# A change to a kernel

A Trainium2 kernel in raw Bass. Each change is traced through the code before it is run; then its result is given, and at the end why.

## The inputs

From the reference program:

~~~python
D_MODEL = 1024
BATCH = 1
SEQ = 1024
DEPTH = 1
CHUNK = 64
S5_WIDTH = 512
S5_GROUP = 16
S5_GROUPS = S5_WIDTH // S5_GROUP
S5_STATE = 64
CONV_WIDTH = 512
CONV_K = 3
ATTN_HEADS = 8
HEAD_DIM = 64
ATTN_WIDTH = ATTN_HEADS * HEAD_DIM
Q_BLOCK = 128
N_BRANCH = 3
MIX_WIDTH = S5_WIDTH + CONV_WIDTH + ATTN_WIDTH
D_FF = 4 * D_MODEL
IN_WIDTH = S5_WIDTH + 3 * CONV_WIDTH + 3 * ATTN_WIDTH + ATTN_HEADS + N_BRANCH * D_MODEL
EPS = 1e-6
NEG_INF = -1e30
N_HEADS = 4
MIX_W = N_HEADS * HEAD_DIM
N_BRANCH_2 = 4
ATT_LEFT_CHUNKS = 8
ATT_BAND = (ATT_LEFT_CHUNKS + 1) * CHUNK
REL_MAX = 256
REL_SIZE = REL_MAX + CHUNK
NEG_BIG = -1e30
HG_BLOCK = 16
LOG_FLOOR = 1e-30
GM_BLOCK = 128
GM_GROUPS = N_HEADS
GM_GROUP_W = MIX_W // GM_GROUPS
CONV_W = 4
LRU_C = 8.0
FFN_HIDDEN = ((8 * D_MODEL // 3 + 255) // 256) * 256
IN_SIZES = [MIX_W] * 11 + [N_BRANCH_2 * D_MODEL]
IN_COLS = sum(IN_SIZES)
_first_inputs = second_inputs
_narrow_inputs = second_inputs
def setup_inputs(seed=0):
    out = dict(first_inputs(seed))
    for name, value in second_inputs(seed + 1).items():
        if name != "x":
            out[name + "_2"] = value
    return out
def setup_inputs(seed=0):
    import zlib
    import numpy as np
    out = dict(_drawn_inputs(seed))
    spreads = {}
    factors = {'b_gate': 8.0,
     's5_a_re': 8.0,
     's5_b_re': 3.307,
     's5_b_im': 3.329,
     's5_c_re': 3.293,
     's5_c_im': 3.295}
    for name, (base, spread) in spreads.items():
        noise = np.random.default_rng([zlib.crc32(name.encode()), seed]).standard_normal(out[name].shape)
        drawn = base * np.exp(spread * noise) if base else spread * noise
        out[name] = __import__('jax').numpy.asarray(drawn.astype(out[name].dtype))
    for name, factor in factors.items():
        out[name] = (out[name] * factor).astype(out[name].dtype)
    return out
~~~

## The kernel

This version passes the check below. Parts that the changes do not touch are left out, as marked.

~~~python
import math
from contextlib import ExitStack, contextmanager
import numpy as np
import concourse.bass as bass
from concourse import mybir
from concourse.alu_op_type import AluOpType as ALU
P = 128
L = 1024
D = 1024
KT = D // P
HALF = 512
HD = 64
EPS = 1e-6
S5_G, S5_P, S5_H = 32, 64, 16
PAIRS = S5_G // 2
T = 8
CH = L // T
FOX_HEADS = 8
# ... lines 19 to 25 left out
LEVELS = 7
# ... lines 27 to 32 left out
AQ, AK, AV, BQ, BF, BI, BG, CU, CV, DX, DG, GATE2 = 0, 2, 4, 6, 8, 10, 12, 14, 16, 18, 20, 22
# ... lines 34 to 39 left out
VEC = {}
for _name, _n in VEC_NAMES:
    VEC[_name] = sum(VEC[m][1] for m in VEC), _n
NVEC = sum(n for _, n in VEC_NAMES)
COUNTERS = []
class Lane:
    def __init__(self, engine, sem, start):
        self.engine, self.sem = engine, sem
# ... lines 48 to 51 left out
        engine.sem_inc(sem, start)
    def after(self, *marks):
        for m in marks:
            if m is not None:
                self.engine.wait_ge(m[0], m[1])
        return self.engine
    def then(self, *marks):
        return self.after((self.sem, self.n), *marks)
    def mark(self, instruction):
        instruction.then_inc(self.sem, self.unit)
        self.n = self.n + self.unit
        self.here += self.unit
        return (self.sem, self.n)
    def last(self):
        return (self.sem, self.n)
    def turn_ago(self, mark):
        return (self.sem, mark[1] - self.per)
class Count(Lane):
    def __init__(self, sem, unit=16):
        self.sem, self.unit = sem, unit
# ... lines 72 to 74 left out
def loop(nc, turns, per):
    start = {c: c.n for c in per}
    fixed = {c: c.n for c in COUNTERS if c not in per}
    with nc.Fori(0, turns) as i:
# ... lines 79 to 81 left out
        assert all(c.here == per[c] for c in per), [(c.sem.name, c.here) for c in per]
        assert all(c.n is fixed[c] for c in fixed), [c.sem.name for c in fixed if c.n is not fixed[c]]
    for c in per:
        c.n, c.per = start[c] + turns * per[c], 0
# ... lines 86 to 89 left out
def _build(nc, ctx, t, out):
    def sb(at, name, shape, dt=F32):
        return at.enter_context(nc.sbuf_tensor(name, shape, dt))
    def sem(name):
        return ctx.enter_context(nc.semaphore(name))
    def scratch(name, shape):
        return nc.dram_tensor(name, shape, F32, kind="Internal").ap()
    proj1, proj2 = scratch("proj1", (N1 + 1, P, L)), scratch("proj2", (N2 + 1, P, L))
    mixed1 = scratch("mixed1", (12, P, L))
    mixed2 = scratch("mixed2", (8, P, L))
# ... lines 100 to 103 left out
    V = Lane(nc.vector, sem("vector"), 1024)
    A = Lane(nc.scalar, sem("scalar"), 1024)
    G = Lane(nc.gpsimd, sem("gpsimd"), 1024)
    PE = Lane(nc.tensor, sem("tensor"), 1024)
    load = Count(sem("load"))
    store = Count(sem("store"))
    loads = [Count(sem(f"load{n}")) for n in range(2)]
    stores = [Count(sem(f"store{n}")) for n in range(2)]
    outs = [Count(sem(f"out{n}")) for n in range(2)]
    SP = nc.sync
    background = []
    class Woven:
        def __init__(self, tiles, n_tiles, points):
            self.tiles, self.n_tiles, self.points = tiles, n_tiles, points
            self.done = self.passed = 0
        def __enter__(self):
            background.append(self)
            return self
        def point(self, n):
            self.passed += n
            self.upto(self.n_tiles * self.passed // self.points)
        def upto(self, n):
            while self.done < min(n, self.n_tiles):
                next(self.tiles)
                self.done += 1
        def __exit__(self, *failed):
            if not failed[0]:
                if self.passed != self.points: print("passed", self.passed, self.points)
                self.upto(self.n_tiles)
                for _ in self.tiles:
                    raise AssertionError("tiles left over")
            background.pop()
# ... lines 136 to 149 stand in the diff
    vec = sb(ctx, "vec", [P, NVEC])
    ident = sb(ctx, "ident", [P, P])
# ... lines 152 to 154 left out
    wide = ctx.enter_context(nc.psum_tensor("wide", [P, L], F32))
    bank = [ctx.enter_context(nc.psum_tensor(f"bank{i}", [P, HALF], F32)) for i in (6, 7)]
    act_hi = sb(ctx, "act_hi", [P, KT, L], F32R)
    act_lo = sb(ctx, "act_lo", [P, KT, L], F32R)
    rs = sb(ctx, "rs", [P, L])
    def col(name, i):
        at = VEC[name][0]
# ... lines 162 to 164 left out
    G.mark(G.then().affine_select(out=ident[:], in_=ident[:], compare_op=ALU.not_equal, fill=1.0, base=0,
                                  pattern=[[-1, P]], channel_multiplier=1))
    G.mark(G.then().memset(causal[:], 0.0))
    G.mark(G.then().affine_select(out=causal[:], in_=causal[:], compare_op=ALU.is_ge, fill=-1e30, base=0,
                                  pattern=[[-1, P]], channel_multiplier=1))
    G.mark(G.then().memset(ones[:], 1.0))
    s_raw = [sem("raw0"), sem("raw1")]
    s_whi = sem("whi")
    s_split = sem("split")
    s_mm = sem("mm")
    for s, e in ((s_whi, nc.scalar), (s_split, nc.gpsimd), (s_mm, nc.tensor)):
        e.sem_inc(s, 2)
    used = {"units": 0, "blocks": 0}
    def split_unit(b, slot, fills):
# ... lines 179 to 182 left out
        nc.gpsimd.tensor_tensor(wlo[:, slot, :], raw[:, slot, :], whi[:, slot, :].bitcast(F32),
                                ALU.subtract).then_inc(s_split, 1)
# ... lines 185 to 191 left out
    def products(i, base, per_turn, n_out, tiles, rhs, evict):
        packed = n_out * tiles == 8 * per_turn
        for o in range(n_out):
            at = (used["blocks"] + o) % 2
            reads, out_pair = pair_read[at], pair[at]
            for k in range(tiles):
                n = o * tiles + k if packed else 8 * o + k
                w, slot = n % 8, (base + n // 8) % 2
                b = i * per_turn + (base + n // 8)
                if w == 0:
                    split_unit(b + 1, 1 - slot, i * (per_turn // 2) + ((base + n // 8 + 1) // 2 + 1))
                    fetch_unit(b + 3, 1 - slot)
                    nc.tensor.wait_ge(s_split, b + 3)
                if k == 0:
                    nc.tensor.wait_ge(reads.sem, reads.n)
                hi, lo = rhs(o, k)
                w_hi, w_lo = (x[:, slot, w * P:(w + 1) * P] for x in (whi, wlo))
                for n_pass, (wt, a) in enumerate(((w_hi, hi), (w_hi, lo), (w_lo, hi))):
                    for h in range(2):
                        last = nc.tensor.matmul(out_pair[:, h * HALF:(h + 1) * HALF], wt, a[:, h * HALF:(h + 1) * HALF],
                                                start=k == 0 and n_pass == 0, stop=k == tiles - 1 and n_pass == 2)
                if w == 7 or (not packed and k == tiles - 1):
                    last.then_inc(s_mm, 1)
# ... lines 215 to 224 stand in the diff
                pass
        else:
            assert per_turn % 2 == 0 and n_out % 2 == 0
            per = dict(per or {})
            per.update({c: n_out // 2 for c in pair_read})
            with loop(nc, turns, per) as i:
                for _ in products(i, used["units"], per_turn, n_out, tiles, rhs, evict):
                    pass
        advance(turns * per_turn, turns * n_out)
# ... lines 234 to 236 left out
            self.tiles = products(0, used["units"], 2, 2, KT, act_rhs, lambda *a: self.evict(*a))
        def tile(self, mark):
            PE.after(mark)
            next(self.tiles)
# ... lines 241 to 246 left out
    def advance(units, blocks):
        used["units"] += units
        used["blocks"] += blocks
    pair_read = [Count(sem(f"pair_read{n}"), 1) for n in range(2)]
    for c in pair_read:
        nc.vector.sem_inc(c.sem, 1)
        c.n = 1
    def act_rhs(o, k):
        return act_hi[:, k, :], act_lo[:, k, :]
# ... lines 256 to 259 left out
        done = []
# ... lines 261 to 274 left out
    def norm_start(x_dram, gain, name, ahead):
        with ExitStack() as at:
            x, sq = sb(at, name + "x", [P, KT, L]), sb(at, name + "s", [P, 2, L])
            arrived = []
            for k in range(KT):
                if k > 1:
                    SP.wait_ge(*arrived[k - 2])
                arrived.append(loads[k % 2].mark(SP.dma_start(x[:, k, :], x_dram[k])))
# ... lines 283 to 293 stand in the diff
        split = V.mark(V.after(a).scalar_tensor_tensor(act_lo[:, k, :], x, g, act_hi[:, k, :].bitcast(F32),
                                                       ALU.mult, ALU.subtract))
# ... lines 296 to 302 left out
    def bridge(y, squares, x_dram, gain, out_dram, next_gain, name, ahead=None):
        barrier()
        with ExitStack() as at:
            x, r = sb(at, name + "x", [P, 4, L]), sb(at, name + "r", [P, L])
            sq = sb(at, name + "s", [P, 2, L])
            scaled, added, split, stored = [], [], [], []
            def fetch(k):
                if k > 3 and next_gain:
                    SP.wait_ge(*split[k - 4])
                    SP.wait_ge(*done[k - 4])
                return loads[k % 2].mark(SP.dma_start(x[:, k % 4, :], x_dram[k]))
            done = []
            arrived = [fetch(0), fetch(1)]
            for h in range(2):
                part = slice(h * HALF, (h + 1) * HALF)
                m = PE.mark(nc.tensor.matmul(wide[:, part], ones[:], squares[:, part], start=True, stop=True))
                y_scale = inv_sqrt(r[:, part], wide[:, part], 1.0 / D, m)
# ... lines 320 to 323 left out
            for k in range(KT):
                xk = x[:, k % 4, :]
                if k < KT - 1:
                    scale(k + 1)
# ... lines 328 to 335 stand in the diff
                if k + 2 < KT:
                    arrived.append(fetch(k + 2))
# ... lines 338 to 345 stand in the diff
    def to_dram(dst, row, buf, gate=None, n=2, first=0):
        def evict(i, o, psum, ready, read):
            slot = o % 2
            stored = outs[slot].last()
            done = read(V.after(ready, stored).tensor_tensor(buf[:, slot, :], psum[:], rs[:], ALU.mult))
            if gate is not None:
                bias = vec[:, bass.ds(i * n + (VEC[gate][0] + first + o), 1)] if gate else 0.0
                done = A.mark(A.after(done).activation(buf[:, slot, :], buf[:, slot, :], ACT.Sigmoid, bias=bias))
            SP.wait_ge(*done)
            outs[slot].mark(SP.dma_start(dst[i * n + (row + o)], buf[:, slot, :]))
        return evict
# ... lines 357 to 367 left out
    def transposes(dst, src, n, width, src_mark, rows=P, free=None, between=None):
        done = free
# ... lines 370 to 390 left out
        def tile(i):
            arrived = loads[0].last()
            def w(tap):
                return vec[:, bass.ds(i + (VEC["conv_w"][0] + tap * 4), 1)]
            V.mark(V.after(arrived).tensor_tensor(xin[:], gc[:], xin[:], ALU.mult))
            V.mark(V.then(stores[1].last()).tensor_scalar(y[:], xin[:], w(2), None, ALU.mult))
            for back in (1, 2):
                V.mark(V.then().scalar_tensor_tensor(y[:, back:], xin[:, :L - back], w(2 - back), y[:, back:],
                                                     ALU.mult, ALU.add))
            v = V.mark(V.then().tensor_tensor(y[:], y[:], gb[:], ALU.mult))
            SP.wait_ge(*v)
            stores[1].mark(SP.dma_start(mixed1[i + 4], y[:]))
        return fetch, tile
    def attention(heads, in_turn, tiles, src, rows, mixed, row0, head_bias, add_bias, name, per, woven, extra=None):
        barrier()
        halves = src.rearrange("b (h p) n -> (b h) p n", h=2)
        out_h = mixed.rearrange("b (h p) n -> (b h) p n", h=2)
        with ExitStack() as at:
# ... lines 409 to 416 left out
            def head(i, aside=None):
# ... lines 418 to 444 left out
                for n, (q0, k0, k1) in enumerate(tiles):
# ... lines 446 to 458 left out
                    if pend:
# ... lines 460 to 467 stand in the diff
                for n in range(L // P):
                    last = nc.tensor.matmul(wide[0:HD, n * P:(n + 1) * P], ot[:, n, :], ident[:], start=True, stop=True)
# ... lines 470 to 479 left out
            barrier()
    def fox_logs():
        barrier()
        n_log = L * FOX_HEADS // P
        with ExitStack() as at:
# ... lines 485 to 503 left out
            barrier()
# ... lines 505 to 516 left out
    def band(woven):
        with ExitStack() as outer:
            edge = sb(outer, "bd_edge", [P, BAND])
            barrier()
# ... lines 521 to 523 left out
            barrier()
# ... lines 525 to 537 left out
    def s5(w):
        barrier()
        RE, IM = 0, 1
        with ExitStack() as keep:
# ... lines 542 to 545 left out
            with ExitStack() as at:
# ... lines 547 to 550 left out
                tmp = sb(at, "s5_tmp", [P, 2, PAIRS, S5_H])
                dg = sb(at, "s5_dg", [S5_H, S5_G])
                load.mark(SP.dma_start(bb[:, 0:2, :, :], t["s5_b"]))
                load.mark(SP.dma_start(cc[:], t["s5_c"]))
# ... lines 555 to 561 stand in the diff
                        return V.mark(V.then().tensor_scalar(o, x, s1, None, op))
# ... lines 563 to 657 left out
                for j in range(T):
# ... lines 659 to 667 stand in the diff
                x = [[sb(at, f"s5_x{c}", [P, PAIRS, CH]) for c in "ri"], [wl[:, :, c, :] for c in range(2)]]
                for o in outs:
                    SP.wait_ge(*o.last())
                for n in range(4):
                    s = n % 2
                    SP.wait_ge(*stores[s].last())
# ... lines 674 to 677 left out
                for s in stores:
                    SP.wait_ge(*s.last())
# ... lines 680 to 685 stand in the diff
                        point()
                        PE.after(got, read)
# ... lines 688 to 696 left out
                for n in range(LEVELS):
# ... lines 698 to 702 left out
                    for half in range(2):
                        p0, p1 = half * 8, half * 8 + 8
                        ar, ai = (scan[:, n, c, p0:p1].unsqueeze(2).to_broadcast([P, 8, w]) for c in range(2))
# ... lines 706 to 713 stand in the diff
                            V.mark(V.then().tensor_tensor(new[c][:, p0:p1, sh:], old[c][:, p0:p1, sh:],
                                                          t0[:, :, 0:w], ALU.add))
                state = x[LEVELS % 2]
                scanned = V.last()
# ... lines 718 to 724 stand in the diff
                            row, o, ps = S5_P * g, (pr - p0) * CH, bank[g]
# ... lines 726 to 737 left out
                SP.wait_ge(*read)
                s5_y_v = s5_y.rearrange("(c g h) j m -> c j h g m", c=2, h=S5_H)
                for c in range(2):
                    for j in range(T):
# ... lines 742 to 747 stand in the diff
                w_here = load.mark(SP.dma_start(glu[:], t["glu"].rearrange("n p k -> p n k")))
# ... lines 749 to 756 stand in the diff
                    PE.after(a, w_here, read)
# ... lines 758 to 760 left out
                    ready = PE.mark(last)
                    read = A.mark(A.after(ready).activation(gates[s], wide[:], ACT.Sigmoid))
                    v = V.mark(V.after(read, stores[s].last()).tensor_tensor(
                        u[:, s, :].rearrange("p (m j) -> p j m", j=T), z[s].rearrange("p (j m) -> p j m", j=T),
                        gates[s].rearrange("p (j m) -> p j m", j=T), ALU.mult))
# ... lines 766 to 825 stand in the diff
                act(kf[:], f[:], ACT.Sigmoid, scale=-1.0)
# ... lines 827 to 832 left out
                act(t0[:], t0[:], ACT.Ln)
# ... lines 834 to 855 stand in the diff
                            last = nc.tensor.matmul(ps[:, m * P:(m + 1) * P],
# ... lines 857 to 874 stand in the diff
                act(t1[:], t1[:], ACT.Exp)
                act(e[:], b[:], ACT.Exp)
# ... lines 877 to 884 stand in the diff
                        last = nc.tensor.matmul(bank[1][h * HD:(h + 1) * HD, n * HD:(n + 1) * HD],
                                                kt[:, n, h * HD:(h + 1) * HD], vt[:, n, h * HD:(h + 1) * HD],
# ... lines 887 to 896 stand in the diff
                        row = slice(h * HD, (h + 1) * HD)
# ... lines 898 to 900 left out
                                                start=False, stop=True)
# ... lines 902 to 918 stand in the diff
        barrier()
        NT = L // P
        with ExitStack() as at:
# ... lines 922 to 928 left out
            for g in range(4):
                got = load.mark(SP.dma_start(b[(g % 2) * HD:(g % 2 + 1) * HD, g // 2, :],
                                             t["gm_b"][g].partition_broadcast(HD)))
            causal_w = G.mark(G.after(got).affine_select(out=w[:], in_=w[:], compare_op=ALU.is_ge, fill=0.0, base=0,
# ... lines 933 to 941 stand in the diff
            vt_ready = None
# ... lines 943 to 945 left out
            for k in range(2):
                for n in range(NT):
                    for g in range(2):
                        last = nc.tensor.matmul(wide[g * HD:(g + 1) * HD, n * P:(n + 1) * P],
# ... lines 950 to 957 stand in the diff
                PE.after(o)
# ... lines 959 to 961 left out
            barrier()
    def lru():
        barrier()
        with ExitStack() as at:
            x, gate, xc, r, ig, la, m = (sb(at, "lr_" + n, [P, L]) for n in ("x", "g", "xc", "r", "i", "la", "m"))
            wa, wx = sb(at, "lr_wa", [P, 2, P]), sb(at, "lr_wx", [P, 2, P])
# ... lines 968 to 975 stand in the diff
            log1p(sp[:, 0, :], (sp[:, 1, :], sp[:, 2, :]), a)
# ... lines 977 to 979 left out
            for k in range(2):
# ... lines 981 to 987 left out
                for back in (1, 2, 3):
                    V.mark(V.then().scalar_tensor_tensor(xc[:, back:], x[:, :L - back], col("lru_cw", (3 - back) * 2 + k),
                                                         xc[:, back:], ALU.mult, ALU.add))
# ... lines 991 to 1004 stand in the diff
                V.mark(V.then(a).tensor_tensor(m[:], r[:], r[:], ALU.mult))
# ... lines 1006 to 1016 left out
            barrier()
    def merge(mixed, proj, gate_row, branches, name):
        tiles = 12 // branches if branches == 3 else 2
        blocks = 4 if branches == 3 else 2
        units = branches * tiles * blocks // 8
        n_in = branches * tiles
        barrier()
        with ExitStack() as at:
            mh, ml = sb(at, name + "h", [P, n_in, L], F32R), sb(at, name + "l", [P, n_in, L], F32R)
            split = []
            for n in range(n_in):
                x = (act_hi if n < KT else act_lo)[:, n % KT, :].bitcast(F32)
                if n > 1:
# ... lines 1030 to 1036 stand in the diff
                n = (o % branches) * tiles + k
                if o < branches:
                    PE.after(split[n])
# ... lines 1040 to 1049 stand in the diff
                gate_in[br].mark(SP.dma_start(gates[:, br, :], proj[i * blocks + (gate_row + 8 * br + block + 1)]))
                if br == branches - 1:
# ... lines 1052 to 1058 left out
            for br in range(branches):
                SP.wait_ge(*gate_in[br].last())
            barrier()
    gate_in = [Count(sem(f"gate_in{n}")) for n in range(4)]
    def mix_out(x_dram, gain, out_dram, next_gain, name, ahead_turns):
# ... lines 1064 to 1073 stand in the diff
    def mlp(ahead, x_dram, gain, out_dram, next_gain, groups, gated, name, ahead_turns=0):
        with ExitStack() as at:
            acc, sq, squares = (sb(at, name + n, w) for n, w in (("acc", [P, KT, L]), ("q", [P, L]), ("ss", [P, L])))
            G.mark(G.then().memset(squares[:], 0.0))
            with ExitStack() as inner:
                hh, hl = sb(inner, name + "hh", [P, 8, L], F32R), sb(inner, name + "hl", [P, 8, L], F32R)
# ... lines 1080 to 1097 left out
                for n, tiles in enumerate(groups):
                    turns, hidden = (tiles, evict_swiglu) if gated else (tiles // 2, evict_relu2)
                    per = {A: 2, V: 2 if gated else 4}
                    if n == 0:
# ... lines 1102 to 1108 stand in the diff
                        if n == 0:
                            done = read(V.after(ready).tensor_copy(dst, psum[:]))
                        else:
# ... lines 1112 to 1118 stand in the diff
            ahead = Ahead(ahead_turns) if ahead_turns else None
            bridge(acc, squares, x_dram, gain, out_dram, next_gain, name, ahead)
            return ahead
    x_in = t["x"]
    SP.wait_ge(*load.last())
# ... lines 1124 to 1126 left out
    with ExitStack() as at:
        buf = sb(at, "p1", [P, 2, L])
        rows = [F_] + [U_ + n for n in range(4)] + [Q_ + n for n in range(12)] + [X_ + n for n in range(12)]
# ... lines 1130 to 1136 stand in the diff
        barrier()
        gates = to_dram(proj1, GATE1, buf, gate="b_gate", n=6)
# ... lines 1139 to 1141 left out
        barrier()
    merge(mixed1, proj1, GATE1, 3, "m1")
    ahead = mix_out(x_in, "g_post_mix", x1, "g_pre_mlp", "o1", 4)
# ... lines 1145 to 1150 stand in the diff
        rest = to_dram(proj2, BQ, buf, n=8)
# ... lines 1152 to 1166 stand in the diff
    mlp(ahead, x3, "norm_ffn_post", out, None, (8, 8, 6), True, "f2")
    for s, n in ((0, (used["units"] + 4) // 2), (1, (used["units"] + 3) // 2)):
        SP.wait_ge(s_raw[s], 16 * n)
    barrier()
# ... lines 1171 to 1181 left out
    parts = [_tiles(f), w[U_:X_], w[Q_:F_], w[X_:Q_], _tiles(w_in[:, n_f + FOX_HEADS:])]
# ... lines 1183 to 1196 left out
    tiles = np.concatenate([p.reshape(-1, P, P) for p in parts] + [np.zeros((3 * 8, P, P), np.float32)])
# ... lines 1198 to 1215 left out
        m, k, _ = blocks.shape
# ... lines 1217 to 1250 left out
~~~

## The check

Each version is built for the chip and then run in the instruction-level simulator with its race detector on. The run must end, and the outputs must be finite and agree with the reference within bounds. A version can fail by a data race, a semaphore race, a deadlock, NaN or inf, wrong values, a read of memory that it has not written, or a refusal by the build. The simulator fills memory that was never written with NaN and refuses most reads of bytes that still belong to an earlier tile. The race detector takes semaphore waits and drains, with what follows from them, as order. Queue order serves between TensorE's matmuls and transposes, except in the row-tile case below; on another engine it does not order a compute instruction's write after an earlier compute instruction's read, whatever the distance. It also counts as data races, when nothing orders them, two engines on one PSUM bank and 32-partition quadrant, reads included; two matmuls from different row tiles of one tiling mode into one bank and quadrant; and two Pool instructions in which different Q7 cores both read or both write the same 16 partitions, the cores being counted from each operand's start partition. A wait on an engine's compute instruction covers its earlier compute instructions. Most reads of SBUF or PSUM bytes last written under another tensor's name are refused, padding included.

## Change 1, to the kernel above

~~~diff
--- before.py
+++ after.py
@@ -136,14 +136,13 @@
     def point(n=1):
         for b in background:
             b.point(n)
-    def barrier(but=None):
+    def barrier():
         marks = [x.last() for x in (V, A, G, PE, load, store, *loads, *stores)]
         if not background:
             marks += [x.last() for x in (*pair_read, *outs)] + [(s_mm, used["units"] + 2)]
-        for e in (nc.vector, nc.scalar, nc.gpsimd, nc.tensor, nc.sync):
+        for e in (nc.vector, nc.scalar, nc.gpsimd, nc.sync):
             for s, n in marks:
-                if e is not but:
-                    e.wait_ge(s, n)
+                e.wait_ge(s, n)
     raw = sb(ctx, "w_raw", [P, 2, KT * P])
     whi = sb(ctx, "w_hi", [P, 2, KT * P], F32R)
     wlo = sb(ctx, "w_lo", [P, 2, KT * P], F32R)
@@ -215,10 +214,8 @@
                     ready = (s_mm, b + 3)
                 elif k == tiles - 1:
                     ready = PE.mark(last)
-                if k < tiles - 1:
-                    yield
+                yield
             evict(i, o, out_pair, ready, reads.mark)
-            yield
     def stage(turns, per_turn, n_out, tiles, rhs, evict, per=None):
         if turns == 1:
             for _ in products(0, used["units"], per_turn, n_out, tiles, rhs, evict):
@@ -283,11 +280,9 @@
             done = []
             for k in range(KT):
                 split = scaled_split(x[:, k, :], gain, k, arrived[k], sq, done)
-                if k < KT - 1:
-                    ahead(k, split)
+                ahead(k, split)
             inv_sqrt(rs[:], wide[:], 1.0 / D, done[-1])
-            barrier(but=nc.tensor)
-            PE.after(V.last())
+            barrier()
     def scaled_split(x, gain, k, mark, sq, done):
         g = col(gain, k)
         a = A.mark(A.after(mark).activation(act_hi[:, k, :], x, ACT.Copy, scale=g))
@@ -328,8 +323,7 @@
                 added.append(G.mark(G.after(scaled[k], arrived[k]).tensor_tensor(xk, xk, y[:, k, :], ALU.add)))
                 if next_gain:
                     split.append(scaled_split(xk, next_gain, k, added[k], sq, done))
-                    if k < KT - 1:
-                        ahead.tile(split[k])
+                    ahead.tile(split[k])
                 if k > 1:
                     SP.wait_ge(*stored[k - 2])
                 SP.wait_ge(*added[k])
@@ -338,8 +332,7 @@
                 stored.append(stores[k % 2].mark(SP.dma_start(out_dram[k], xk)))
             if next_gain:
                 inv_sqrt(rs[:], wide[:], 1.0 / D, done[-1])
-            barrier(but=nc.tensor)
-            PE.after(V.last())
+            barrier()
     def square_sum(y, sq, squares, mark):
         a = A.mark(A.after(mark, G.last()).activation(sq, y, ACT.Square))
         G.mark(G.after(a).tensor_tensor(squares, squares, sq, ALU.add))
@@ -460,8 +453,7 @@
                         o_read = scale(n - 1)
                     x = A.mark(A.after(x).activation(sc, sc, ACT.Exp, bias=st[:, sl, 0:1], accum_out=st[:, sl, 1:2]))
                     pend = (n, k0, w // P, x)
-                for _ in range(3):
-                    point()
+                point(3)
                 weigh(*pend)
                 scaled = scale(n)
                 PE.after(scaled, scores_read)
@@ -555,7 +547,7 @@
                 got = load.mark(SP.dma_start(dg[:], t["s5_d"]))
                 a_re, a_im, log_dt = (vec[:, VEC[n][0]:VEC[n][0] + PAIRS] for n in ("a_re", "a_im", "log_dt"))
                 def tt(o, x, y, op):
-                    point()
+                    point(0.35)
                     return V.mark(V.then().tensor_tensor(o, x, y, op))
                 def ts(o, x, s1, op, s2=None, op2=None):
                     if op2 is None:
@@ -659,9 +651,9 @@
                     load.mark(SP.dma_start(dl[j * S5_H:(j + 1) * S5_H, :, :].rearrange("p g (a b) -> p g a b", a=T),
                                            kp[:, :, T - 1 - j:2 * T - 1 - j, :]))
                 barrier()
-            w.upto(5 * KT)
+            w.upto(5 * KT + 1)
             fox_logs()
-            point(40)
+            point(20)
             with ExitStack() as at:
                 u = sb(at, "s5_ut", [P, 2, L])
                 uc = sb(at, "s5_uc", [P, S5_G, CH])
@@ -680,6 +672,7 @@
                 for j in range(T):
                     got = load.mark(SP.dma_start(uc[j * S5_H:(j + 1) * S5_H, :, :],
                                                  s5_u[:, j, :].rearrange("(g h) m -> h g m", h=S5_H)))
+                point(20)
                 read = V.last()
                 for pr in range(0, PAIRS, 4):
                     for c in (RE, IM):
@@ -706,8 +699,7 @@
                         xr, xi = (old[c][:, p0:p1, 0:w] for c in range(2))
                         for c, (f0, f1, op) in enumerate((((xr, ar), (xi, ai), ALU.subtract),
                                                           ((xi, ar), (xr, ai), ALU.add))):
-                            for _ in range(4):
-                                point()
+                            point(2.3)
                             V.mark(V.then().tensor_tensor(t0[:, :, 0:w], *f0, ALU.mult))
                             V.mark(V.then().tensor_tensor(t1[:, :, 0:w], *f1, ALU.mult))
                             V.mark(V.then().tensor_tensor(t0[:, :, 0:w], t0[:, :, 0:w], t1[:, :, 0:w], op))
@@ -718,7 +710,7 @@
                 y = [x[(LEVELS + 1) % 2][c][:] for c in range(2)]
                 read = None
                 for p0 in range(0, PAIRS, 4):
-                    point()
+                    point(2)
                     PE.after(scanned, read)
                     for pr in range(p0, p0 + 4):
                         for g in range(2):
@@ -742,6 +734,7 @@
                         store.mark(SP.dma_start(s5_y_v[c, j], y[c][j * S5_H:(j + 1) * S5_H, :, :]))
                 SP.wait_ge(*store.last())
                 barrier()
+                point(10)
                 z, gates = ([uc[:, g + T * c:g + T * c + T, :].rearrange("p a b -> p (a b)") for c in range(2)]
                             for g in (0, 2 * T))
                 glu = sb(at, "s5_glu", [P, 4, P])
@@ -749,8 +742,7 @@
                 read = None
                 for n in range(4):
                     s = n % 2
-                    for _ in range(8):
-                        point()
+                    point(8)
                     SP.wait_ge(*V.last())
                     a = loads[s].mark(SP.dma_start(z[s], s5_y.rearrange("(n p) j m -> n p (j m)", p=P)[n]))
                     a = A.mark(A.after(a).activation(z[s], z[s], ACT.Gelu_apprx_tanh))
@@ -766,60 +758,63 @@
                     SP.wait_ge(*v)
                     stores[s].mark(SP.dma_start(mixed1[n], u[:, s, :]))
                 barrier()
-    def hgrn(woven):
+    def hgrn_constants(at):
+        masks = sb(at, "hg_mask", [P, LEVELS + 1, P])
+        reset = sb(at, "hg_reset", [P, L])
+        heads = sb(at, "hg_heads", [P, P])
+        lb = sb(at, "hg_lb", [P, 3, 2])
+        for n in range(LEVELS):
+            w = P >> (n + 1)
+            m = masks[:, n, :].rearrange("p (a b c) -> p a b c", b=2, c=w)[:, :, 1, :]
+            G.mark(G.then().memset(masks[:, n, :], 0.0))
+            G.mark(G.then().memset(m, 1.0))
+            G.mark(G.then().affine_select(out=m, in_=m, compare_op=ALU.is_ge, fill=0.0, base=0,
+                                          pattern=[[-2 * w, P // (2 * w)], [0, w]], channel_multiplier=1))
+            G.mark(G.then().affine_select(out=m, in_=m, compare_op=ALU.is_ge, fill=0.0, base=w - 1,
+                                          pattern=[[2 * w, P // (2 * w)], [0, w]], channel_multiplier=-1))
+        G.mark(G.then().tensor_copy(masks[:, LEVELS, :], ident[:]))
+        G.mark(G.then().memset(reset[:], 1.0))
+        G.mark(G.then().memset(reset[:].rearrange("p (a b) -> p a b", b=P)[:, :, 0:1], 0.0))
+        G.mark(G.then().memset(heads[:], 0.0))
+        G.mark(G.then().memset(heads[0:HD, 0:HD], 1.0))
+        G.mark(G.then().memset(heads[HD:P, HD:P], 1.0))
+        G.then()
+        x, oml, tmp = lb[:, 0, :], lb[:, 1, :], lb[:, 2, :]
+        logits = vec[:, VEC["lb"][0]:VEC["lb"][0] + 2]
+        v = V.mark(nc.vector.tensor_tensor(x, logits, logits, ALU.subtract))
+        a = A.mark(A.after(v).activation(x, x, ACT.Exp))
+        V.mark(V.after(a).reciprocal(tmp, x))
+        V.mark(V.then().tensor_tensor(tmp, tmp, x, ALU.mult))
+        V.mark(V.then().tensor_tensor(x, tmp, tmp, ALU.subtract))
+        V.mark(V.then().tensor_scalar(oml, x, -1.0, 1.0, ALU.mult, ALU.add))
+        return masks, reset, heads, lb
+    def hgrn(constants, woven):
         barrier()
         NT = L // P
         with ExitStack() as at:
             q, f, vi, g, kf, b, e, t0, t1, o = (sb(at, "hg_" + n, [P, L]) for n in
                                                 ("q", "f", "v", "g", "k", "b", "e", "t0", "t1", "o"))
             sc = sb(at, "hg_sc", [P, NT, 2, P])
-            masks = sb(at, "hg_mask", [P, LEVELS + 1, P])
-            reset = sb(at, "hg_reset", [P, L])
             vt, kt = sb(at, "hg_vt", [P, NT, P]), sb(at, "hg_kt", [P, NT, P])
             st = sb(at, "hg_st", [P, NT + 1, HD])
             dec = sb(at, "hg_dec", [P, NT])
-            heads = sb(at, "hg_heads", [P, P])
-            lb = sb(at, "hg_lb", [P, 3, 2])
-            for n in range(LEVELS):
-                w = P >> (n + 1)
-                m = masks[:, n, :].rearrange("p (a b c) -> p a b c", b=2, c=w)[:, :, 1, :]
-                G.mark(G.then().memset(masks[:, n, :], 0.0))
-                G.mark(G.then().memset(m, 1.0))
-                G.mark(G.then().affine_select(out=m, in_=m, compare_op=ALU.is_ge, fill=0.0, base=0,
-                                              pattern=[[-2 * w, P // (2 * w)], [0, w]], channel_multiplier=1))
-                G.mark(G.then().affine_select(out=m, in_=m, compare_op=ALU.is_ge, fill=0.0, base=w - 1,
-                                              pattern=[[2 * w, P // (2 * w)], [0, w]], channel_multiplier=-1))
-            G.mark(G.then().tensor_copy(masks[:, LEVELS, :], ident[:]))
-            G.mark(G.then().memset(reset[:], 1.0))
-            G.mark(G.then().memset(reset[:].rearrange("p (a b) -> p a b", b=P)[:, :, 0:1], 0.0))
-            G.mark(G.then().memset(heads[:], 0.0))
-            G.mark(G.then().memset(heads[0:HD, 0:HD], 1.0))
-            G.mark(G.then().memset(heads[HD:P, HD:P], 1.0))
+            masks, reset, heads, lb = constants
             G.mark(G.then().memset(st[:, 0, :], 0.0))
-            x, oml, tmp = lb[:, 0, :], lb[:, 1, :], lb[:, 2, :]
-            logits = vec[:, VEC["lb"][0]:VEC["lb"][0] + 2]
-            v = V.mark(nc.vector.tensor_tensor(x, logits, logits, ALU.subtract))
-            a = A.mark(A.after(v).activation(x, x, ACT.Exp))
-            V.mark(V.after(a).reciprocal(tmp, x))
-            V.mark(V.then().tensor_tensor(tmp, tmp, x, ALU.mult))
-            V.mark(V.then().tensor_tensor(x, tmp, tmp, ALU.subtract))
-            V.mark(V.then().tensor_scalar(oml, x, -1.0, 1.0, ALU.mult, ALU.add))
             barrier()
             def tt(out, x, y, op, *after):
-                point()
                 return V.mark(V.then(*after).tensor_tensor(out, x, y, op))
             def act(out, x, fn, *after, **kw):
-                point()
                 return A.mark(A.then(V.last(), *after).activation(out, x, fn, **kw))
-            per = {V: 83, A: 34, G: 28, PE: 39, load: 64, stores[0]: 16, outs[0]: 96, outs[1]: 96,
-                   pair_read[0]: 6, pair_read[1]: 6}
+            per = {V: 83, A: 32, G: 28, PE: 39, load: 64, stores[0]: 16, outs[0]: 80, outs[1]: 80,
+                   pair_read[0]: 5, pair_read[1]: 5}
             with loop(nc, 2, per) as i, woven(i):
                 for m in (V, A, G, PE):
                     SP.wait_ge(*m.last())
                 for buf, row in ((q, BQ), (f, BF), (vi, BI), (g, BG)):
                     load.mark(SP.dma_start(buf[:], proj2[i + row]))
                 got = load.last()
-                V.after(got)
+                point(10)
+                V.after(got, stores[0].last())
                 lbc, omc = (lb[:, n, bass.ds(i, 1)] for n in range(2))
                 act(q[:], q[:], ACT.Silu, got)
                 act(g[:], g[:], ACT.Silu)
@@ -834,22 +829,24 @@
                 a = act(t1[:], t1[:], ACT.Ln)
                 tt(t0[:], t0[:], t1[:], ALU.add, a)
                 V.mark(V.then().tensor_tensor_scan(b[:], reset[:], t0[:], 0.0, ALU.mult, ALU.add))
+                def exponents(n):
+                    w = P >> (n + 1)
+                    b4, e4 = (x[:].rearrange("p (a c w) -> p a c w", c=2, w=w) for x in (b, e))
+                    mid = b4[:, :, 0, w - 1:w].to_broadcast([P, L // (2 * w), w])
+                    tt(e4[:, :, 1, :], b4[:, :, 1, :], mid, ALU.subtract)
+                    tt(e4[:, :, 0, :], mid, b4[:, :, 0, :], ALU.subtract)
+                    return act(e[:], e[:], ACT.Exp)
+                def factors(exps, used_up):
+                    tt(t0[:], q[:], e[:], ALU.mult, exps, used_up)
+                    return tt(t1[:], kf[:], e[:], ALU.mult)
+                ready, (qx, kx) = factors(exponents(0), PE.last()), (t0, t1)
                 for n in range(LEVELS + 1):
-                    if n < LEVELS:
-                        w = P >> (n + 1)
-                        b4, e4 = (x[:].rearrange("p (a c w) -> p a c w", c=2, w=w) for x in (b, e))
-                        mid = b4[:, :, 0, w - 1:w].to_broadcast([P, L // (2 * w), w])
-                        PE_done = PE.last()
-                        tt(e4[:, :, 1, :], b4[:, :, 1, :], mid, ALU.subtract)
-                        tt(e4[:, :, 0, :], mid, b4[:, :, 0, :], ALU.subtract)
-                        a = act(e[:], e[:], ACT.Exp)
-                        tt(t0[:], q[:], e[:], ALU.mult, a, PE_done)
-                        ready = tt(t1[:], kf[:], e[:], ALU.mult)
-                        qx, kx = t0, t1
-                    else:
+                    point(6)
+                    if n == LEVELS:
                         ready, (qx, kx) = V.last(), (q, kf)
-                    for n2 in range(4):
-                        ps = (wide[:, 0:HALF], wide[:, HALF:L], bank[0][:], bank[1][:])[n2]
+                    done = []
+                    banks = (wide[:, 0:HALF], wide[:, HALF:L], bank[0][:], bank[1][:])
+                    for n2, ps in enumerate(banks):
                         PE.after(ready, sc_read[n2] if n else None)
                         for m in range(4):
                             tile, h = 4 * (n2 // 2) + m, n2 % 2
@@ -857,18 +854,23 @@
                                                     kx[h * HD:(h + 1) * HD, tile * P:(tile + 1) * P],
                                                     qx[h * HD:(h + 1) * HD, tile * P:(tile + 1) * P],
                                                     start=True, stop=True)
-                        pr = PE.mark(last)
+                        done.append(PE.mark(last))
+                    if n + 1 < LEVELS:
+                        exps = exponents(n + 1)
+                    for n2, ps in enumerate(banks):
                         dst = sc[:, 4 * (n2 // 2):4 * (n2 // 2) + 4, n2 % 2, :]
                         src = ps.rearrange("p (m n) -> p m n", n=P)
                         mk = masks[:, n, :].unsqueeze(1).to_broadcast([P, 4, P])
                         if n == 0:
-                            sc_read[n2] = tt(dst, src, mk, ALU.mult, pr)
+                            sc_read[n2] = tt(dst, src, mk, ALU.mult, done[n2])
                         else:
                             part = o[:, (n2 % 2) * HALF:(n2 % 2 + 1) * HALF].rearrange("p (m n) -> p m n", n=P)
-                            sc_read[n2] = tt(part, src, mk, ALU.mult, pr, sc_add[n2 % 2])
+                            sc_read[n2] = tt(part, src, mk, ALU.mult, done[n2], sc_add[n2 % 2])
                             sc_add[n2 % 2] = G.mark(G.then(sc_read[n2]).tensor_tensor(dst, dst, part, ALU.add))
                     if n == 0:
                         sc_add[0] = sc_add[1] = V.last()
+                    if n + 1 < LEVELS:
+                        ready = factors(exps, done[-1])
                 b3, t3 = (x[:].rearrange("p (a n) -> p a n", n=P) for x in (b, t1))
                 blast = b3[:, :, P - 1:P]
                 tt(t3, blast.to_broadcast([P, NT, P]), b3, ALU.subtract, PE.last())
@@ -877,8 +879,10 @@
                 a = act(dec[:], blast.rearrange("p a n -> p (a n)"), ACT.Exp)
                 tt(t1[:], t1[:], kf[:], ALU.mult, a)
                 ready = tt(t0[:], q[:], e[:], ALU.mult)
+                point(4)
                 transposes(vt, lambda j: vi[:, j * P:(j + 1) * P], NT, P, ready)
                 done = transposes(kt, lambda j: t1[:, j * P:(j + 1) * P], NT, P, A.last())
+                point(3)
                 PE.after(done)
                 for n in range(NT):
                     for h in range(2):
@@ -887,10 +891,11 @@
                                                 start=True, stop=True)
                 pr = PE.mark(last)
                 V.after(pr)
+                point(5)
                 for n in range(NT):
-                    point()
                     V.mark(V.then().scalar_tensor_tensor(st[:, n + 1, :], st[:, n, :], dec[:, n:n + 1],
                                                          bank[1][:, n * HD:(n + 1) * HD], ALU.mult, ALU.add))
+                point(3)
                 PE.after(V.last(), sc_add[0], sc_add[1])
                 for n in range(NT):
                     for h in range(2):
@@ -902,17 +907,18 @@
                 pr = PE.mark(last)
                 v = V.mark(V.then(pr).tensor_copy(o[:], wide[:]))
                 a = act(t1[:], o[:], ACT.Square)
+                point(2)
                 PE.after(a)
                 for h in range(2):
                     last = nc.tensor.matmul(wide[:, h * HALF:(h + 1) * HALF], heads[:], t1[:, h * HALF:(h + 1) * HALF],
                                             start=True, stop=True)
                 inv_sqrt(e[:], wide[:], 1.0 / HD, PE.mark(last))
+                point(5)
                 gain = vec[:, bass.ds(i + VEC["hgrn_g"][0], 1)]
                 V.mark(V.then().scalar_tensor_tensor(o[:], o[:], gain, e[:], ALU.mult, ALU.mult))
                 v = tt(o[:], o[:], g[:], ALU.mult)
                 SP.wait_ge(*v)
-                st_ = stores[0].mark(SP.dma_start(mixed2[i + 2], o[:]))
-                V.after(st_)
+                stores[0].mark(SP.dma_start(mixed2[i + 2], o[:]))
             barrier()
     sc_read, sc_add = {}, {}
     def gmlp():
@@ -933,9 +939,9 @@
                                                          pattern=[[0, 4], [1, P]], channel_multiplier=-1))
             A.mark(A.after(got).activation(v[:], v[:], ACT.Gelu_apprx_tanh))
             a = A.mark(A.then().activation(u[:], u[:], ACT.Gelu_apprx_tanh))
+            point(14)
             r = rms_scale([v[:, 0, :], v[:, 1, :]], sq, rstd, 1.0 / 256, a)
-            for _ in range(6):
-                point()
+            point(8)
             for k in range(2):
                 n = V.mark(V.after(r).scalar_tensor_tensor(v[:, k, :], v[:, k, :], col("gmlp_g", k), rstd[:],
                                                            ALU.mult, ALU.mult))
@@ -950,8 +956,7 @@
                                                 vt[:, k, n, g * HD:(g + 1) * HD], w[:, 2 * k + g, :],
                                                 start=True, stop=True)
                 ready = PE.mark(last)
-                for _ in range(4):
-                    point()
+                point(3)
                 o = V.mark(V.after(ready).tensor_tensor(
                     sq[:, k, :].rearrange("p (n m) -> p n m", m=P), wide[:].rearrange("p (n m) -> p n m", m=P),
                     b[:, k, :].unsqueeze(1).to_broadcast([P, NT, P]), ALU.add))
@@ -968,8 +973,7 @@
             sp = sb(at, "lr_sp", [P, 4, 2])
             load.mark(SP.dma_start(wa[:], t["lru_w"][0].rearrange("k p n -> p k n")))
             load.mark(SP.dma_start(wx[:], t["lru_w"][1].rearrange("k p n -> p k n")))
-            for _ in range(4):
-                point()
+            point(6)
             lam = vec[:, VEC["lru_lam"][0]:VEC["lru_lam"][0] + 2]
             a = A.mark(nc.scalar.activation(sp[:, 0, :], lam, ACT.Abs))
             a = A.mark(A.then().activation(sp[:, 0, :], sp[:, 0, :], ACT.Exp, scale=-1.0))
@@ -991,14 +995,14 @@
                 c = V.last()
                 read = None
                 for w, dst, bias in ((wa, r, "lru_ba"), (wx, ig, "lru_bx")):
-                    for _ in range(6):
-                        point()
+                    point(3 if read else 8)
                     PE.after(c, read)
                     for h in range(2):
                         last = nc.tensor.matmul(wide[:, h * HALF:(h + 1) * HALF], w[:, k, :],
                                                 xc[:, h * HALF:(h + 1) * HALF], start=True, stop=True)
                     ready = PE.mark(last)
                     read = A.mark(A.then(ready).activation(dst[:], wide[:], ACT.Sigmoid, bias=col(bias, k)))
+                point(16)
                 decay = sp[:, 3, k:k + 1]
                 A.mark(A.then(V.last()).activation(la[:], r[:], ACT.Tanh, scale=decay))
                 a = A.mark(A.then().activation(r[:], r[:], ACT.Exp, scale=decay))
@@ -1030,7 +1034,10 @@
                     SP.wait_ge(*loads[n % 2].last())
                 split.append(split_act(x, mh[:, n, :], ml[:, n, :], loads[n % 2].mark(SP.dma_start(x, mixed[n]))))
             gates = sb(at, name + "g", [P, branches, L])
-            m, part = sb(at, name + "m", [P, L]), rs
+            m = sb(at, name + "m", [P, L])
+            parts = [rs, rs]
+            if branches == 4:
+                parts[1] = sb(at, name + "p", [P, L])
             for br in range(branches):
                 gate_in[br].mark(SP.dma_start(gates[:, br, :], proj[gate_row + 8 * br]))
             def rhs(o, k):
@@ -1040,10 +1047,12 @@
                 return mh[:, n, :], ml[:, n, :]
             def evict(i, o, psum, ready, read):
                 block, br = o // branches, o % branches
+                part = parts[br % 2]
                 if br == 0:
                     done = read(V.then(ready, gate_in[br].last()).tensor_tensor(m[:], gates[:, br, :], psum[:], ALU.mult))
                 else:
-                    done = read(V.after(ready, gate_in[br].last(), G.last())
+                    free = (G.sem, G.n - (parts[0] is not parts[1] and br > 1))
+                    done = read(V.after(ready, gate_in[br].last(), free)
                                 .tensor_tensor(part[:], gates[:, br, :], psum[:], ALU.mult))
                     G.mark(G.then(done).tensor_tensor(m[:], m[:], part[:], ALU.add))
                 SP.wait_ge(*done)
@@ -1064,10 +1073,16 @@
         with ExitStack() as at:
             y, sq, squares = (sb(at, name + n, w) for n, w in (("y", [P, KT, L]), ("q", [P, L]), ("ss", [P, L])))
             G.mark(G.then().memset(squares[:], 0.0))
+            merged = V.last()
+            nc.tensor.wait_ge(V.sem, V.n - 1)
+            def rhs(o, k):
+                if o == 0 and k == KT - 1:
+                    PE.after(merged)
+                return act_rhs(o, k)
             def evict(i, o, psum, ready, read):
                 dst = y[:, bass.ds(i * 2 + o, 1), :].rearrange("p a n -> p (a n)")
                 square_sum(dst, sq[:], squares[:], read(V.after(ready).tensor_copy(dst, psum[:])))
-            stage(4, 2, 2, KT, act_rhs, evict, per={A: 2, G: 2})
+            stage(4, 2, 2, KT, rhs, evict, per={A: 2, G: 2})
             ahead = Ahead(ahead_turns)
             bridge(y, squares, x_dram, gain, out_dram, next_gain, name, ahead)
             return ahead
@@ -1102,7 +1117,8 @@
                         ahead.run(hidden, per)
                     else:
                         stage(turns, 2, 2, KT, act_rhs, hidden, per=per)
-                    nc.tensor.wait_ge(*V.last())
+                    hidden_last = V.last()
+                    nc.tensor.wait_ge(V.sem, V.n - 2)
                     final = n == len(groups) - 1
                     def evict(i, o, psum, ready, read, n=n, final=final):
                         dst = acc[:, bass.ds(i * 2 + o, 1), :].rearrange("p a n -> p (a n)")
@@ -1112,7 +1128,11 @@
                             done = read(V.after(ready).tensor_tensor(dst, dst, psum[:], ALU.add))
                         if final:
                             square_sum(dst, sq[:], squares[:], done)
-                    stage(4, 2, 2, tiles, lambda o, k: (hh[:, k, :], hl[:, k, :]), evict,
+                    def hidden_rhs(o, k, last=hidden_last, tiles=tiles):
+                        if o == 0 and k == tiles - 1:
+                            PE.after(last)
+                        return hh[:, k, :], hl[:, k, :]
+                    stage(4, 2, 2, tiles, hidden_rhs, evict,
                           per={A: 2, G: 2} if final else None)
                     for e in (nc.scalar, nc.vector):
                         e.wait_ge(s_mm, used["units"] + 2)
@@ -1130,7 +1150,7 @@
         def evict(i, o, *rest):
             to_dram(proj1, rows[o] - o, buf)(i, o, *rest)
         n = len(rows)
-        with Woven(products(0, used["units"], n, n, KT, act_rhs, evict), n * KT, 399) as w:
+        with Woven(products(0, used["units"], n, n, KT, act_rhs, evict), n * KT, 233.45) as w:
             norm_start(x_in, "g_pre_mix", "n1", lambda k, mark: (PE.after(mark), w.upto(k + 1)))
             s5(w)
         advance(n, n)
@@ -1145,6 +1165,7 @@
     ahead = mlp(ahead, x1, "g_post_mlp", x2, "norm_mix_pre", (8, 8, 8, 8), False, "f1", 3)
     with ExitStack() as at:
         buf = sb(at, "p2", [P, 2, L])
+        hgrn_const = hgrn_constants(at)
         ahead.run(to_dram(proj2, AQ, buf), out_per)
         barrier()
         first = dict(used)
@@ -1152,15 +1173,16 @@
         band(lambda i: Woven(products(i, first["units"], 8, 8, KT, act_rhs, rest), 8 * KT, 48))
         advance(16, 16)
         barrier()
-        gates = to_dram(proj2, GATE2, buf, gate="", n=12)
+        gates = to_dram(proj2, GATE2, buf, gate="", n=10)
         base = dict(used)
-        hgrn(lambda i: Woven(products(i, base["units"], 12, 12, KT, act_rhs, gates), 12 * KT, 90))
-        advance(24, 24)
-        barrier()
-        with Woven(products(0, used["units"], 8, 8, KT, act_rhs, to_dram(proj2, GATE2 + 24, buf, gate="")), 8 * KT, 42):
+        hgrn(hgrn_const, lambda i: Woven(products(i, base["units"], 10, 10, KT, act_rhs, gates), 10 * KT, 80))
+        advance(20, 20)
+        barrier()
+        gates = to_dram(proj2, GATE2 + 20, buf, gate="")
+        with Woven(products(0, used["units"], 12, 12, KT, act_rhs, gates), 12 * KT, 88):
             gmlp()
             lru()
-        advance(8, 8)
+        advance(12, 12)
         barrier()
     merge(mixed2, proj2, GATE2, 4, "m2")
     ahead = mix_out(x2, "norm_mix_post", x3, "norm_ffn_pre", "o2", 8)
~~~

### Trace

1. The hunks in order.
 - `barrier`: loses its `but` argument, and `nc.tensor` leaves the list of waiting engines.
 - `products`: yields after every tile, before `evict`.
 - `norm_start`: `ahead` also runs for k=7; `PE.after(V.last())` goes.
 - `bridge`: `ahead.tile` also runs for k=7; its tail loses the same PE wait.
 - attention, s5, gmlp, lru: `point` weights change, some fractional; `w.upto(5 * KT + 1)`.
 - hgrn: constants move to `hgrn_constants`; per-turn counts A 34→32, outs 96→80, pair_read 6→5; exponents are pipelined; the final `V.after(st_)` becomes a wait at the head of the turn.
 - merge: a second `part` buffer for four branches, with wait `free`.
 - mix_out and mlp: PE waits for `V.n - 1` and `V.n - 2`, and the rest at the last k.
 - Driver: 10+10+12 gate rows instead of 12+12+8; Woven points 233.45, 80, 88.

2. The yield. With `tiles`=8, tile k=7 now issues its matmuls, sets `ready` and yields; `evict` runs at the following `next`. `norm_start` calls `w.upto(8)` at k=7, so eight tiles of block 0 are issued and its evict, which reads `rs`, is not. `inv_sqrt(rs...)` is then emitted before that evict. `upto(41)` before `fox_logs` makes sure that tile 40 has run, which first runs the evict of block 4. At exit `for _ in self.tiles` resumes the generator once past its last yield, runs the last evict and ends; no extra tile appears. This closes.

3. Fractional points. `self.n_tiles * self.passed // self.points` gives a whole float; `min(n, self.n_tiles)` caps it, and `done` stays an integer. A mismatch of `passed` and `points` only prints. Indices never become floats. Closed.

4. hgrn counts. The woven products give 10 blocks per turn: A has 10 sigmoids instead of 12, hence 34−2=32; outs 5×16=80; pair_read 5. `packed` is 10·8 = 8·10. Slot parity: per_turn 10 is even. Rows: turn 0 fills GATE2+0..9, turn 1 10..19, the last Woven 20..31, which makes 32 = 4·8. `advance(20, 20)` and `advance(12, 12)` match.

5. hgrn pipelining. Does `exponents(n+1)` overwrite `e` while `factors` still reads it? `tt` is `V.then(...)`, behind the earlier V read. Exp on ScalarE is `A.then(V.last())`. `factors(exps, done[-1])` waits for the matmuls that read `t0` and `t1`, since `done[-1]` is the last group of that level. The mask multiply waits `done[n2]`. For n=7, `ready` is V.last(). The store of `o` is now guarded by `V.after(got, stores[0].last())` at the next turn's head; `o` is first written there by V. Closed.

6. Constants. `hgrn_constants` writes masks, reset and heads on G, and lb on V and A. V, A and G are still barrier participants, and bridge's final barrier precedes these writes, so the old bytes are released. PE reads `heads` after `PE.after(a)`, having earlier waited on `sc_add`, a later G mark. Closed.

7. merge. `parts` for four branches: br=1 uses parts[1] and waits G.n; br=2 uses parts[0] and waits G.n−1, which covers the previous block's br=2 add; br=3 uses parts[1] and waits G.n−1, the add of br=1. Each `free` covers the last reader of its buffer. The 4 KiB growth is legal fp32 SBUF on VectorE and GpSimd.

8. mlp waits. In the gated case V marks 2 per turn and a turn makes one hidden tile; in relu2 4 per turn for two tiles. `V.n - 2` therefore leaves at most the last tile unwaited, and `hidden_rhs` waits `last` at k=tiles−1 of o=0 before PE uses it. Closed.

9. The barrier without TensorE. Which PE instruction leaned on it alone? In `bridge`:
 `barrier()` … `m = PE.mark(nc.tensor.matmul(wide[:, part], ones[:], squares[:, part], start=True, stop=True))`.
 This is issued on `nc.tensor` directly, not through `PE.after`. The lines from `barrier()` to this matmul are all printed and none is a PE wait. Who writes `squares`? `square_sum`: V copies psum, A squares after that mark, then `G.mark(G.after(a).tensor_tensor(squares, squares, sq, ALU.add))`.

10. Run the end of mix_out's `stage(4, 2, 2, KT, rhs, evict, ...)`. Last trip i=3, o=1: PE issues 8 tiles of matmuls, the last incrementing s_mm. Then evict: V waits `ready`, copies y[7]; A squares; G adds into `squares`. Next on PE is the bridge matmul reading squares columns 0..511. In the former version PE first waited G.last(), set in the barrier's marks; now only V, A, G and SP wait.

11. Could another PE wait cover it? The `s_split` wait in `products` covers a G instruction issued before the last evict, at w==0, while the final add depends on the last matmul's result, so no wait PE met before that matmul can include it. `reads` waits concern V's reading of earlier blocks. `Ahead(ahead_turns)` builds a generator, which issues nothing until `next`; its tiles come later, in the k loop. In the last mlp `ahead_turns` is 0, so there is not even an `Ahead`, and the waits on s_mm right after the stage are on `nc.scalar` and `nc.vector`, not on `nc.tensor`.

12. Could queue order or the loop's end serve? PE and GpSimd are separate queues; the Trainium skill's architecture page says engines run in parallel and synchronise only through semaphores. Parts of `loop` are left out (lines 79 to 81); nothing printed shows a barrier there, and the explicit barrier at the head of `bridge` was the printed order. The accesses are G writing and PE reading the same bytes of `squares`, all 128 partitions.

13. The removed `PE.after(V.last())` also leaves `inv_sqrt`'s read of `wide` without a printed barrier before later PE writes there; some of those writers are partly in left-out lines, so no claim rests on them.

14. Weighing. Woven order, counts, buffer reuse and hidden-tile waits close. The `squares` read in `bridge` has no wait at any of its calls, first met at the first mix_out. It reads written but possibly incomplete sums; with the race detector on, an unordered G write and PE read is the first expected failure, ahead of wrong values. The forecast is a data race; the remaining doubt is the left-out loop lines.

Verdict before the run: it fails with a data race (chance of passing: 9 in 100).

### Result

The version failed with a data race.

~~~text
RaceCondition: Single-core race (core 0)
READ(o1ss) without proper synchronization with prior op WRITE(o1ss) which is Pool instruction #107, but this READ is only synchronized with Pool instructions through #106.
Prior Instruction I-6848 :  PL TensorTensor wait:S[scalar]>=R[Pool_tmp_6845] out=[dt.float32@o1ss_set:[[1024, 128], [1, 1024]]] in=[dt.float32@o1ss_set:[[1024, 128], [1, 1024]], dt.float32@o1q_set:[[1024, 128], [1, 1024]]] op=AluOpType.add  update:S[gpsimd]++1
Current Instruction I-7023 :  PE Matmult out=[dt.float32@wide_set:[[1024, 128], [1, 512]]] in=[dt.float32@o1ss_set:[[1024, 128], [1, 512]], dt.float32@ones_set:[[128, 128], [1, 128]]] start_tensor_calc=True stop_tensor_calc=True tile_size=(128, 128) tile_position=(0, 0)  update:S[tensor]++1
~~~

## Trying a fix

Steps 9 to 11 found this fault: WRITE(o1ss), Pool instruction #107 (I-6848), is the `squares` add of o=0 in the last trip, and I-7023 is `bridge`'s matmul, synchronized only through #106. TensorE needs `G.last()` there; one edit serves every `bridge` call.

~~~diff
--- before.py
+++ after.py
@@ -311,5 +311,5 @@
             for h in range(2):
                 part = slice(h * HALF, (h + 1) * HALF)
-                m = PE.mark(nc.tensor.matmul(wide[:, part], ones[:], squares[:, part], start=True, stop=True))
+                m = PE.mark(PE.after(G.last()).matmul(wide[:, part], ones[:], squares[:, part], start=True, stop=True))
                 y_scale = inv_sqrt(r[:, part], wide[:, part], 1.0 / D, m)
             def scale(k):
~~~

`G.last()` at the matmul names the final add into `squares`, which follows the square on A and the copy on V, so earlier reads of `wide` by those engines are ordered too. No count or space changes, and the add never waits for this matmul, so no cycle arises. The later band, hgrn, gmlp, lru and four-branch merge have not been shown clean; their printed TensorE uses carry waits, while left-out lines keep some doubt. Chance of passing: 83 in 100.

The patched version passed the check.

The run confirms that with `PE.after(G.last())` before the matmul no race on `o1ss` is reported, and the whole check passes; the patched version was not run on a chip. It cures the fault by supplying only the needed order, and the second half's wait normally finds the count already reached. Nothing of the change is given up: TensorE stays out of `barrier`. Its other hunks were not tested singly. What the try says of printed waits goes too far for `gmlp`: no wait is printed before the first matmul into `wide` that stands in its own lines, and lines 943 to 945 in front of it are left out.

## Why change 1 failed

The rule is on the Trainium skill's architecture page: engines run in parallel and synchronise only through semaphores. Before the change, `barrier()` at the head of `bridge` held `nc.tensor` too, and its marks include `G.last()`. Without that wait a chip could read a sum lacking the last block's squares, giving a wrong scale; this was not run on one.

The trace in hindsight. Steps 9 to 12 decided it, and step 14 placed it rightly at the first mix_out. Step 12 rested in part on the left-out lines of `loop`; the message settles that they do not order the pair. Step 13 left open the `inv_sqrt` read of `wide` after `PE.after(V.last())` went. The patched version still lacks that line and passed, so the checker found no race there; that pass settles nothing about a chip.

To carry over. When an engine is removed from a shared barrier, go through that engine's reads and writes that leaned on each call. Each read must be ordered after the other engines' earlier writes of those bytes, and each write after their earlier reads and writes, by a wait of its own or by one that follows from other waits. Look first where the instruction is issued directly on the engine without a wait.
